# A change to a kernel

A Trainium2 kernel in raw Bass. Each change is traced through the code before it is run; then its result is given, and at the end why.

## The inputs

From the reference program:

~~~python
D_MODEL = 1024
BATCH = 1
SEQ = 256
DEPTH = 1
CHUNK = 64
EPS = 1e-6
D_CONV = D_MODEL
CONV_K = 31
SSM_EXPAND = 2
D_INNER = SSM_EXPAND * D_MODEL
SSM_HEADDIM = 64
SSM_HEADS = D_INNER // SSM_HEADDIM
SSM_GROUPS = 4
SSM_HPG = SSM_HEADS // SSM_GROUPS
SSM_STATE = 128
SSM_CONV_K = 4
N_BRANCHES = 2
IN_GLU = 2 * D_CONV
IN_Z = D_INNER
IN_XBC = D_INNER + 2 * SSM_GROUPS * SSM_STATE
IN_DT = SSM_HEADS
IN_GATE = N_BRANCHES * D_MODEL
D_IN_PROJ = IN_GLU + IN_Z + IN_XBC + IN_DT + IN_GATE
MOE_GROUPS = 8
MOE_EXPERTS_PER_GROUP = 8
N_EXPERTS = MOE_GROUPS * MOE_EXPERTS_PER_GROUP
MOE_TOP_K = 2
D_FF_EXPERT = D_MODEL // 2
MOE_BLOCK = 128
DEPTH_2 = 2
MLA_HEADS = 8
MLA_NOPE = 64
MLA_ROPE = 32
MLA_QK = MLA_NOPE + MLA_ROPE
MLA_V = 64
MLA_Q_RANK = 384
MLA_KV_RANK = 256
ROPE_BASE = 10000.0
Q_BLOCK = 128
GLA_HEADS = 4
GLA_DK = 64
GLA_DV = 128
GLA_GATE_RANK = 16
GLA_TAU = 16.0
GLA_CHUNK = 64
S5_CH = 512
S5_GROUP = 16
S5_GROUPS = S5_CH // S5_GROUP
S5_STATE = 64
def setup_inputs(seed=0):
    out = dict(first_inputs(seed))
    for name, value in second_inputs(seed + 1).items():
        if name != "x":
            out[name + "_2"] = value
    return out
def setup_inputs(seed=0):
    import zlib
    import numpy as np
    out = dict(_drawn_inputs(seed))
    spreads = {}
    factors = {'norm1_g': 7.474,
     'cv_dw_b': 8.0,
     'cv_ln_g': 8.0,
     'cv_ln_b': 8.0,
     'ssm_conv_b': 8.0,
     'd_skip': 99.575,
     'ssm_norm_g': 8.0,
     'b_grp': 8.0,
     'b_er': 7.026,
     'norm1_g_2': 2.864,
     'mla_q_norm_g_2': 8.0,
     'mla_kv_norm_g_2': 8.0,
     'mla_q_head_g_2': 8.0,
     'mla_k_head_g_2': 8.0,
     'gla_b_gate_2': 2.951,
     'gla_out_g_2': 5.898,
     's5_lam_re_2': 64.0,
     's5_lam_im_2': 16.573,
     's5_b_re_2': 31.744,
     's5_b_im_2': 31.768,
     's5_c_re_2': 32.36,
     's5_c_im_2': 32.544,
     's5_log_dt_2': 21.202,
     's5_b_glu_2': 58.622,
     'gate_b_2': 8.0,
     'norm2_g_2': 4.143}
    for name, (base, spread) in spreads.items():
        noise = np.random.default_rng([zlib.crc32(name.encode()), seed]).standard_normal(out[name].shape)
        drawn = base * np.exp(spread * noise) if base else spread * noise
        out[name] = jnp.asarray(drawn.astype(out[name].dtype))
    for name, factor in factors.items():
        out[name] = (out[name] * factor).astype(out[name].dtype)
    return out
~~~

## The kernel

This version passes the check below. Parts that the changes do not touch are left out, as marked.

~~~python
from contextlib import ExitStack
import numpy as np
import concourse.bass as bass
from concourse import mybir
F32 = mybir.dt.float32
I32 = mybir.dt.int32
U32 = mybir.dt.uint32
F32R = mybir.dt.float32r
ALU = mybir.AluOpType
ACT = mybir.ActivationFunctionType
AX = mybir.AxisListType
D = 1024
T = 256
# ... lines 14 to 20 left out
NEXP = 64
# ... lines 22 to 33 left out
CONST = [("ident", 128), ("ones", 128), ("amask", 128), ("lmask", 128), ("before", 128), ("iota", 256), ("upto", 64),
         ("kthr", 8), ("shift", 1), ("m64", 64), ("first", 2), ("id32", 32), ("cos", 32), ("sin", 32), ("index", 1)]
ROWS = [("brt", 72), ("qhg0", 96), ("khg0", 96), ("qhg1", 96), ("khg1", 96)]
def offsets(table):
    at, out = 0, {}
    for name, width in table:
        out[name] = (at, width)
# ... lines 41 to 46 stand in the diff
    "mm_pt": ("mm_x", 24), "mm_spread": ("mm_rt", 2), "ginv": ("tail", 24), "mm_q": ("x_turned", 8),
    "cut_high": ("fallen", 32), "cut_low": ("pos", 2), "oc_high": ("logits", 1), "oc_low": ("dst", 2),
    "mid_mean": ("neg", 2), "mid_inverse": ("dv", 2), "out_half": ("group_sum", 2), "demodulated": ("asg", 2), "ff_high": ("high", 16), "ff_low": ("low", 16), "mm_ff": ("mm_tail", 24),
    "angle": ("ada_row", 12), "eb": ("exp", 32), "exped": ("ln1p", 1), "gate_ln": ("n1", 8), "nh": ("silu_c", 1), "w_high": ("silu_c", 9), "gelu": ("silu_c", 23), "glu": ("sg", 8),
    "groot": ("uc_high", 8), "gsq": ("xa", 24), "head_root": ("xt", 24), "mg_high": ("yc_high", 8), "n_high": ("z_high", 8), "hid_high": ("zg", 32),
    "at": ("centred", 8), "bc": ("col", 1), "branch": ("conv", 24), "fraction": ("dt", 1), "gate_in": ("gt", 4),
    "gqk": ("mod", 12), "h_mid": ("mu", 1), "h_out": ("n1_scaled", 8), "uc_sum": ("pads", 2), "head_sum": ("pads", 3), "expert_end0": ("par", 16), "expert_end1": ("x", 16), "expert_end2": ("const", 16), "hid_low": ("rest", 1), "hid_sq": ("taps", 8), "hid_sum": ("cs_parts", 1),
# ... lines 54 to 56 left out
class Line:
    def __init__(self, e, sem):
        self.e, self.sem, self.count, self.last = e, sem, {}, None
    def after(self, *results):
        for r in results:
            self.e.wait_ge(*r)
        if not results and self.last is not None:
            self.e.wait_ge(*self.last)
            self.last = None
        return self.e
    def done(self, ins, sem=None):
        sem = self.sem if sem is None else sem
        n = self.count[sem.name] = self.count.get(sem.name, 0) + 1
        ins.then_inc(sem, 1)
        self.last = (sem, n)
        return self.last
class Ring:
    def __init__(self, e, banks, named, emptied):
        self.e, self.banks, self.open, self.named, self.emptied = e, list(banks), set(), named, emptied
    def take(self, name):
        b = next(b for b in self.banks if b not in self.open)
        self.banks.remove(b)
        self.banks.append(b)
        self.open.add(b)
        self.named[name] = b
        if b in self.emptied:
            self.e.wait_ge(*self.emptied.pop(b))
        return b
    def until(self, b, sem, n):
        self.open.discard(b)
        self.emptied[b] = (sem, n)
class Kernel:
    def __init__(self, nc, ctx, a, out):
        self.nc, self.ctx, self.a, self.out = nc, ctx, a, out
        self.sems = {}
# ... lines 92 to 97 stand in the diff
        ro, rn = offsets(ROWS)
        self.par_t, self.const_t, self.rows_t = self.sb("par", [128, pn]), self.sb("const", [128, cn]), self.sb("rows", [128, rn])
        self.par = lambda name: self.par_t[:, po[name][0]:po[name][0] + po[name][1]]
        self.con = lambda name: self.const_t[:, co[name][0]:co[name][0] + co[name][1]]
        self.row = lambda name: self.rows_t[:, ro[name][0]:ro[name][0] + ro[name][1]]
        self.mod = self.sb("mod", [128, 48])
# ... lines 104 to 107 left out
            self.ring = first.enter_context(nc.sbuf_tensor("ring", [128, NSLOT, 4096], F32))
# ... lines 109 to 116 left out
        self.held, self.bank = {}, {}
    def sb(self, name, shape, dt=F32):
        return self.ctx.enter_context(self.nc.sbuf_tensor(name, shape, dt))
    def s(self, name):
        name = AFTER[name][0] if name in AFTER else name
        if name not in self.sems:
            self.sems[name] = self.ctx.enter_context(self.nc.semaphore(f"s_{name}"))
        return self.sems[name]
    def at(self, name, n):
        return self.s(name), AFTER[name][1] + n if name in AFTER else n
    def tiles(self, at, n):
        return self.ar[:, at:at + n, :]
    def flat(self, at, n):
        return self.ar[:, :, :].rearrange("p a b -> p (a b)")[:, at * 256:at * 256 + n]
# ... lines 131 to 138 left out
    def turn(self, e, out, x, n=128):
        return e.transpose(out, x, self.con("ident")[0:n, 0:n])
# ... lines 141 to 145 left out
    return w[128 * k0:128 * k1, c0:c1].rearrange("(k p) n -> p k n", p=128)
SQ = {"n1": 0, "h": 8, "moe": 16, "in0": 24, "cq0": 32, "ckv0": 35, "cq1": 37, "ckv1": 40}
# ... lines 148 to 153 stand in the diff
    o.done(o.after().activation(k.tiles(85 + g % 2, 1)[:, 0, :], x, ACT.Square), k.s("square"))
def token_sum(k, e, g, r, first, last):
    e.wait_ge(*k.at("square", g + 1))
    if first:
        e.wait_ge(*k.at("root", r))
    for tt in range(2):
        ins = e.matmul(k.pb[SUMS][:, tt:tt + 1], k.tiles(85 + g % 2, 1)[:, 0, 128 * tt:128 * tt + 128], k.con("ones")[:, 0:1],
                       start=(first and tt == 0), stop=(last and tt == 1))
    ins.then_inc(k.s("squared_sum"), 1)
def square_sum(k, e, g, r, first, last):
    e.wait_ge(*k.at("square", g + 1))
    if first and r:
        e.wait_ge(*k.at("root", r))
    e.matmul(k.pb[SUMS][:, 0:T], k.con("ones"), k.tiles(85 + g % 2, 1)[:, 0, :], start=first, stop=last).then_inc(k.s("squared_sum"), 1)
def added_square(k, o, name, m, x):
    at = ADDED[name]
# ... lines 170 to 175 left out
    at, sums = ADDED[name], k.tiles(89, 1)[:, 0, :]
# ... lines 177 to 180 left out
def added_sum(k, e, name):
    e.wait_ge(*k.at("square_added", 7 * ADDED[name] + 7))
    e.matmul(k.pb[SUMS][:, 0:T], k.con("ones"), k.tiles(89, 1)[:, 0, :], start=True, stop=True).then_inc(k.s("norm_sum"), 1)
# ... lines 184 to 189 left out
        before = m - 2 if (m - 2) % 4 else m - 3
# ... lines 191 to 198 left out
def group_product(k, e, g):
    e.wait_ge(*k.at("group_added", 3 * g + 3))
    e.wait_ge(*k.at("root", ROOT["y"] + g))
    e.matmul(k.pb[SUMS][:, 0:T], k.con("ones"), group_tile(k, 4 * g), start=True, stop=True).then_inc(k.s("group_summed"), 1)
def root(k, o, r, end, width):
    grouped = 0 <= r - ROOT["y"] < 4
    o.e.wait_ge(*(k.at("group_summed", end) if grouped else k.at("norm_sum", ADDED[end] + 1) if end in ADDED else k.at("squared_sum", end)))
    if r:
        o.e.wait_ge(*k.at("inverse", r))
    o.done(o.after().activation(k.tiles(87, 1)[:, 0, :], k.pb[SUMS][:, 0:T], ACT.Sqrt, scale=1.0 / width, bias=k.eps), k.s("root"))
def inverse_square(k, o, l):
    o.e.wait_ge(*k.at("norm_sum", ADDED[f"mid{l}"] + 1))
    inv = k.tiles(88, 1)[:, 0, :]
    o.done(o.after().tensor_scalar(inv, k.pb[SUMS][:, 0:T], 1.0 / D, k.eps, ALU.mult, ALU.add), k.s("mid_mean"))
# ... lines 213 to 221 left out
SPLIT = [("a", 0), ("b", 1), ("a", 1)] + [("x", n) for n in range(4)]
# ... lines 223 to 256 left out
def mixer_sp(k, e):
# ... lines 258 to 261 left out
    for n, (what, i) in enumerate(LOADS):
# ... lines 263 to 265 left out
        wide = 128 if what == "dt" else 512
        w = {"ada": a["w_ada"], "dt": a["w_dt"]}.get(what, w_in)
        e.dma_start(k.slot(n % 4, [128, 8, wide]), w_tile(w, 0, 8, c0, c0 + wide)).then_inc(k.s(f"slot{n % 4}"), 16)
# ... lines 269 to 278 left out
    e.dma_start(k.flat(33, 576).rearrange("p (k n) -> p k n", n=72), a["w_rt"].rearrange("(k p) n -> p k n", p=128)).then_inc(k.s("w_rt"), 16)
# ... lines 280 to 289 left out
        self.cs, self.dt, self.ex = sm[:, 0, :], sm[:, 1, :], sm[:, 2, :]
# ... lines 291 to 306 left out
        e.matmul(p, wh, both, start=first, stop=False)
        return e.matmul(k.pb[b][:, 0:T], wl, xh, start=False, stop=False)
    e.matmul(k.pb[b][:, 0:T], wl, xh, start=False, stop=False)
    return e.matmul(p, wh, both, start=False, stop=True)
# ... lines 311 to 344 left out
        ins = e.matmul(k.pb[b][:, i:4:2], k.scratch(17, 256)[:, 128 * i:128 * i + 128], k.con("first"), start=True, stop=True)
    ins.then_inc(k.s("ada_columns"), 1)
    ring.until(b, *k.at("mod", blk + 1))
def mixer_pe(k, e, emptied):
    m_ = Mix(k)
    n1, uc, xa, z = m_.n1, m_.uc, m_.xa, m_.z
    ring = Ring(e, [0, 1, 2, 3, 4, 5, 6], k.bank, emptied)
# ... lines 352 to 376 left out
        for kt in range(8):
# ... lines 378 to 399 left out
    b, ins = product(("dt", 0), mixer_slot(k, e, "dt", 0, [128, 8, 128]), 0)
# ... lines 401 to 412 left out
        b, ins = product(("f", n), w, 128 * (n % 4))
# ... lines 414 to 420 left out
        ins = k.turn(e, k.pb[b][:, 32 * i:32 * i + 32], x, 32)
# ... lines 422 to 481 left out
    e.matmul(k.pb[b][:, 0:T], k.con("ones"), k.tiles(90, 1)[:, 0, :], start=True, stop=True).then_inc(k.s("mean_sum"), 1)
# ... lines 483 to 496 left out
    moe = Moe(k)
# ... lines 498 to 525 left out
    e.matmul(k.pb[b][:, 0:72], k.con("ones"), moe.const, start=True, stop=True).then_inc(k.s("mm_rt"), 1)
# ... lines 527 to 556 left out
        for half in range(2):
# ... lines 558 to 567 left out
    for half in range(2):
# ... lines 569 to 586 left out
    o.done(o.after().activation(m_.ex, m_.ex, ACT.Exp, scale=-1.0))
    o.done(o.after().activation(m_.ea, k.par("alog"), ACT.Exp))
    o.done(o.after().activation(m_.ex, m_.ex, ACT.Ln, bias=1.0), k.s("ln1p"))
# ... lines 590 to 698 left out
def mixer_ve(k, e, o):
    m_ = Mix(k)
    n1, uc, xa, z, g, ut, xt = m_.n1, m_.uc, m_.xa, m_.z, m_.g, m_.ut, m_.xt
    cs, dt, ex, rest, col = m_.cs, m_.dt, m_.ex, m_.rest, m_.col
# ... lines 703 to 710 left out
        o.done(o.after().tensor_tensor(k.mod[:, c0:c0 + 4], k.pb[k.bank["mod", blk]][:, 0:4], k.par("bada")[:, c0:c0 + 4], ALU.add), k.s("mod"))
# ... lines 712 to 723 left out
        for half in range(2):
# ... lines 725 to 754 left out
    for m in range(24):
        j = m % 3
        e.wait_ge(*k.at("xt", m + 1))
        more = 4 + m // 4 < len(SPLIT)
# ... lines 759 to 778 left out
        o.done(o.after().tensor_tensor_scan(cs[:, s], k.con("ones"), ex[:, s], 0.0, ALU.mult, ALU.add))
# ... lines 780 to 871 left out
    moe = Moe(k)
# ... lines 873 to 899 left out
def mixer_po(k, e):
    e.wait_ge(*k.at("mod", 4))
    e.dma_start(k.rows_t[:, :], k.a["rows"].partition_broadcast(128).squeeze(1)).then_inc(k.s("rows"), 16)
    e.wait_ge(*k.at("mod", 8))
    e.wait_ge(*k.at("rows", 16))
    e.dma_start(k.shift.rearrange("(m q) -> q m", q=128), k.mod[:, 24:32], allow_slow_non_contiguous=True).then_inc(k.s("rows"), 16)
# ... lines 906 to 911 left out
        self.at, self.f = 0, k.flat(8, 1280)
        pair = lambda n: self.new(2 * n).rearrange("p (t n) -> p t n", t=2)
        self.lg = pair(72)
        self.gm, self.em, self.em2, self.gi, self.ei, self.ei2, self.oh8, self.el, self.el2 = (pair(8) for _ in range(9))
        self.pr = pair(64)
        self.neg, self.ssum, self.gif, self.eif, self.eif2, self.dv, self.ex = (self.new(2) for _ in range(7))
# ... lines 918 to 931 left out
        self.ht = k.flat(6, 512).rearrange("p (f n) -> p f n", f=4)
        self.yb = k.flat(24, 1024)
# ... lines 934 to 938 left out
QUADS = NEXP // 4
# ... lines 940 to 943 left out
GAINED = 2
# ... lines 945 to 948 left out
    where, at = HOMES[n % MATRICES]
# ... lines 950 to 970 left out
def in_sections(k, e, quad, count, q):
    with e.If(count > 4 * q - NEAR):
        quad(q)
        e.wait_ge(*k.at("combined", q + 1))
# ... lines 975 to 983 left out
        for half in range(2):
# ... lines 985 to 1023 left out
def moe_pe(k, e, emptied):
    v = Moe(k)
    emptied[SUMS] = k.at("root", ROOT["h"] + 1)
    ring = Ring(e, [0, 1, 2, SUMS], k.bank, emptied)
    ones = k.con("ones")
    lg = ring.take(("lg", 0))
    e.wait_ge(*k.at("logits", 1))
    for tt in range(2):
        ins = k.turn(e, k.pb[lg][:, 72 * tt:72 * tt + 72], v.rl[0:72, 128 * tt:128 * tt + 128], 72)
    ins.then_inc(k.s("logits_turned"), 1)
    ring.until(lg, *k.at("lg", 3))
    for tt in range(2):
        for half in range(2):
# ... lines 1037 to 1041 left out
    for tt in range(2):
        b = ring.take(("place", tt))
        e.wait_ge(*k.at("asg", tt + 1))
        pairs = [(k.con("before"), v.asg[:, tt, :])] + [(ones, v.asg[:, 0, :])] * tt
        k.group(e, k.pb[b][:, 0:64], pairs).then_inc(k.s("place"), 1)
        ring.until(b, *k.at("pos", tt + 1))
    more = 6
    k.bank["count", 0] = more
    e.wait_ge(*emptied.pop(more))
    k.group(e, k.pb[more][0:64, 0:1], [(v.asg[:, i, :], ones[:, 0:1]) for i in range(2)]).then_inc(k.s("counted"), 1)
    def count_more(step):
        p = k.pb[more]
        e.wait_ge(*k.at("blocks", step))
        if step == 1:
            e.matmul(p[0:64, 2:5], k.con("upto")[0:64, :], v.nb, start=True, stop=True)
            e.matmul(p[0:64, 5:8], ones[0:64, 0:64], v.nb, start=True, stop=True).then_inc(k.s("counted"), 1)
        elif step == 2:
            e.matmul(p[0:64, 8:9], k.con("upto")[0:64, :], v.pick[:, 0:1], start=True, stop=True)
            e.matmul(p[0:64, 9:10], ones[0:64, 0:64], v.pick[:, 1:2], start=True, stop=True).then_inc(k.s("counted"), 1)
        else:
            e.matmul(p[0:1, 10:10 + NMORE], k.con("index")[0:64, :], v.cmp, start=True, stop=True)
            e.matmul(p[:, PLACES:PLACES + 64], ones[0:64, :], v.dg, start=True, stop=True).then_inc(k.s("counted"), 1)
            emptied[more] = k.at("dst", 2)
# ... lines 1065 to 1067 left out
    def combine(q):
        if q == 0:
            for b in range(3, 7):
# ... lines 1071 to 1080 stand in the diff
            e.wait_ge(*k.at("nt", 4))
        e.wait_ge(*k.at("sel", q + 1))
        def gather(half):
# ... lines 1084 to 1090 left out
        if q:
            gather(1)
            if q < QUADS:
# ... lines 1094 to 1118 left out
        b = ring.take(("ht", q))
# ... lines 1120 to 1122 left out
        ins.then_inc(k.s("h_turned"), 1)
        ring.until(b, *k.at("ht", q + 1))
        e.wait_ge(*k.at("ht", q + 1))
# ... lines 1126 to 1137 stand in the diff
        if q >= QUADS:
            combine(q)
    kept = {}
    all_quads(k, e, lambda q: (kept.update(emptied) if q == QUADS else None, quad(q)), lambda: combine(QUADS - 1))
    emptied.update(kept)
    e.wait_ge(*emptied.pop(SUMS))
    for m in range(8):
        emptied[3 + m // 2] = k.at("h_moe", m + 1)
    e.wait_ge(*emptied.pop(GAINED))
    emptied[GAINED] = k.at("normed_sum", 1)
# ... lines 1148 to 1155 stand in the diff
    e.wait_ge(*k.at("inverse", ROOT["h"]))
    o.done(o.after().activation(v.root, k.pb[SUMS][:, 0:2], ACT.Sqrt, scale=1.0 / D, bias=k.eps), k.s("root"))
# ... lines 1158 to 1163 left out
    for tt in range(2):
        e.wait_ge(*k.at("neg", tt + 1))
        o.done(o.after().activation(v.junk[:, tt, :], v.lg[:, tt, 0:8], ACT.Exp, bias=v.neg[:, tt:tt + 1], accum_out=v.ssum[:, tt:tt + 1]), k.s("group_sum"))
        e.wait_ge(*k.at("dv", tt + 1))
        o.done(o.after().activation(v.ex[:, tt:tt + 1], v.dv[:, tt:tt + 1], ACT.Exp), k.s("ex"))
    def quad(q):
# ... lines 1170 to 1174 left out
        o.done(o.after().activation(v.hs, k.pb[k.bank["h", 2 * q]][:, :], ACT.Silu), k.s("silu_h"))
        e.wait_ge(*k.at("sw_turned", q + 1))
# ... lines 1177 to 1191 stand in the diff
    o.done(o.after().activation(k.tiles(87, 1)[:, 0, :], k.tiles(89, 1)[:, 0, :], ACT.Sqrt, scale=1.0 / D, bias=k.eps), k.s("root"))
def moe_sum(k, m):
    return k.pb[3 + m // 2][:, 256 * (m % 2):256 * (m % 2) + 256]
def moe_ve(k, e, o):
    v = Moe(k)
    iota, lg = k.con("iota"), v.lg
    e.wait_ge(*k.at("rows", 16))
    e.wait_ge(*k.at("mm_rt", 1))
    o.done(o.after().tensor_tensor(v.brt, k.pb[k.bank["const", 0]][:, 0:72], k.row("brt"), ALU.add), k.s("lg"))
    o.done(e.tensor_tensor(k.misc[:, 20:28], k.par("fg"), k.par("n1g0"), ALU.mult))
    o.done(e.tensor_tensor(squared_gain(k), k.par("fg"), k.par("fg"), ALU.mult))
    e.wait_ge(*k.at("root", ROOT["h"] + 1))
    o.done(e.reciprocal(v.inv, v.root), k.s("inverse"))
    both = range(2)
# ... lines 1206 to 1208 left out
    t = [o.done(e.scalar_tensor_tensor(lg[:, tt, :], k.pb[k.bank["lg", 0]][:, 72 * tt:72 * tt + 72], v.inv[:, tt:tt + 1], v.brt, ALU.mult, ALU.add), k.s("lg")) for tt in both]
    t = [o.done(o.after(t[tt]).max(v.gm[:, tt, :], lg[:, tt, 0:8])) for tt in both]
    t = [o.done(o.after(t[tt]).max_index(v.gi[:, tt, :].bitcast(U32), v.gm[:, tt, :], lg[:, tt, 0:8])) for tt in both]
    t = [o.done(o.after(t[tt]).tensor_copy(v.gif[:, one[tt]], v.gi[:, tt, 0:1].bitcast(U32))) for tt in both]
    t = [o.done(o.after(t[tt]).tensor_scalar(v.oh8[:, tt, :], iota[:, 0:8], v.gif[:, one[tt]], None, ALU.is_equal)) for tt in both]
    t = [o.done(o.after(t[tt]).tensor_tensor(v.pr[:, tt, :].rearrange("p (g n) -> p g n", n=8), lg[:, tt, 8:72].rearrange("p (g n) -> p g n", n=8),
                                             v.oh8[:, tt, :].unsqueeze(2).to_broadcast([128, 8, 8]), ALU.mult)) for tt in both]
# ... lines 1216 to 1237 left out
    for tt in both:
        e.wait_ge(*k.at("place", tt + 1))
        p = k.pb[k.bank["place", tt]][:, 0:64].unsqueeze(1).to_broadcast([128, 2, 64])
        u.append(o.done(e.tensor_tensor(v.ppr[:, tt, :, :], v.oh[:, tt, :, :], p, ALU.mult), k.s("pos")))
# ... lines 1242 to 1246 left out
    def weights():
        e.wait_ge(*k.at("group_sum", 2))
        e.wait_ge(*k.at("ex", 2))
        t = [o.done(o.after().scalar_tensor_tensor(v.ssum[:, one[tt]], v.ex[:, one[tt]], 1.0, v.ssum[:, one[tt]], ALU.add, ALU.mult)) for tt in both]
        t = [o.done(o.after(t[tt]).reciprocal(v.wt[:, tt, 0:1], v.ssum[:, one[tt]])) for tt in both]
        for tt in both:
            o.done(o.after(t[tt]).tensor_tensor(v.wt[:, tt, 1:2], v.wt[:, tt, 0:1], v.ex[:, one[tt]], ALU.mult))
    def count_more(step):
# ... lines 1255 to 1269 left out
        elif step == 2:
# ... lines 1271 to 1281 left out
            o.done(o.after().tensor_scalar(v.bs, v.bs, float(BLKROWS), k.con("shift")[0:64, :], ALU.mult, ALU.add))
            o.done(o.after().tensor_scalar(v.dg, k.con("ident")[0:64, 0:64], v.bs, None, ALU.mult), k.s("blocks"))
        else:
            o.done(o.after().tensor_scalar(k.tab[0:1, 0:NMORE], p[0:1, 10:10 + NMORE], float(NEXP - 1), None, ALU.min), k.s("table"))
            o.done(e.tensor_copy(k.tab[0:1, NMORE:NMORE + 1], v.most[0:1, :]), k.s("table"))
            b = p[:, PLACES:PLACES + 64].unsqueeze(1).to_broadcast([128, 2, 64])
# ... lines 1288 to 1295 left out
    def quad(q):
# ... lines 1297 to 1309 left out
        for half in range(2):
# ... lines 1311 to 1314 left out
            shift = v.shift[:, 4 * half:4 * half + 4].unsqueeze(2).to_broadcast([128, 4, 128])
# ... lines 1316 to 1332 left out
        if q:
            e.wait_ge(*k.at("mm_2", 2 * q))
        o.done(o.after().tensor_copy(v.ht.rearrange("p f n -> p (f n)"), k.pb[k.bank["ht", q]][:, :]), k.s("ht"))
        if q == 0:
            count_more(3)
        e.wait_ge(*k.at("mm_2", 2 * q + 2))
        if q:
            e.wait_ge(*k.at("combined", q))
# ... lines 1341 to 1350 stand in the diff
    summed = k.tiles(89, 1)[:, 0, :]
    o.done(o.after().tensor_tensor(summed, k.pb[GAINED][:, 0:T], inv, ALU.mult))
    o.done(o.after().tensor_tensor(summed, summed, inv, ALU.mult), k.s("normed_sum"))
    o.done(e.tensor_copy(final_norm(k), inv))
def final_norm(k):
    return k.tiles(92, 1)[:, 0, :]
# ... lines 1357 to 1363 stand in the diff
         ("gq1", None, 288, 128, "ac"),
         ("su0", (2096, 2608), 128, 128, "ac"), ("su1", None, 256, 128, "ac"), ("su2", None, 384, 128, "ac"), ("gr3", None, 0, 128, "ac"),
# ... lines 1366 to 1368 left out
         ("lr", (1696, 2096), 0, 16, "ve"), ("gr0", None, 16, 128, "ac"), ("gr1", None, 144, 128, "ac"), ("gr2", None, 272, 128, "ac")]
UNITS += [(f"gate{m}", (2736 + 128 * m, 3248 + 128 * m) if m % 4 == 0 else None, 128 * (m % 4), 128, "ac") for m in range(24)]
AT = {u[0]: i for i, u in enumerate(UNITS)}
NUNIT = len(UNITS)
# ... lines 1373 to 1380 left out
class Units:
    def __init__(self, parts, behind=0):
        self.parts, self.behind, self.asked, self.n = parts, behind, 0, 0
    def more(self, count):
        self.asked += count
        while self.n < self.asked - self.behind:
            self.n += next(self.parts)
    def settle(self):
        while self.n < self.asked:
            self.n += next(self.parts)
    def upto(self, name):
        self.asked = max(self.asked, AT[name] + 1)
        while self.n <= AT[name]:
            self.n += next(self.parts)
# ... lines 1395 to 1397 left out
for _s in range(4):
    PHASES += [(_p, _s) for _p in ("score", "mask", "exp", "prob", "turn_p", "keep_p")]
# ... lines 1400 to 1406 stand in the diff
    for step, tiles in enumerate(TILES):
        if leading:
            units.more(tiles)
        main(*PHASES[2 * step])
        first_branch(step)
        space(*SPACE[step])
        if not leading:
            units.more(tiles)
# ... lines 1415 to 1421 stand in the diff
class Layer:
    def __init__(self, k, l):
# ... lines 1424 to 1427 left out
        self.gv = k.flat(37, 1024).rearrange("p (t n) -> p t n", t=2)
        self.gate = [k.tiles(at, 1)[:, 0, :] for at in (*range(41, 57), *range(20, 25), 91, 92, 89)]
        self.kpe = k.misc[:, 192:256].rearrange("p (t n) -> p t n", t=2)
        self.lr = k.tiles(89, 1)[:, 0, :]
        self.qt = k.scratch(0, 2048).rearrange("p (h n) -> p h n", h=8)
        self.kt = k.scratch(8, 2048).rearrange("p (h n) -> p h n", h=8)
# ... lines 1434 to 1436 left out
        self.v = k.flat(65, 1024).rearrange("p (t h n) -> p t h n", t=2, h=8)
# ... lines 1438 to 1445 left out
        self.at = k.scratch(17, 512).rearrange("p (b n) -> p b n", b=2)
        self.gsq = k.scratch(20, 1024).rearrange("p (h n) -> p h n", h=4)
        self.groot, self.ginv = k.scratch(24, 256), k.scratch(0, 256)
        self.bt = [k.flat(57 + 2 * i, 512).rearrange("p (t n) -> p t n", t=4) for i in range(2)]
        self.ct = [k.flat(61 + 2 * i, 512).rearrange("p (s n) -> p s n", s=16) for i in range(2)]
        buf = [k.flat(69 + 2 * i, 512).rearrange("p (q n) -> p q n", q=2) for i in range(8)]
# ... lines 1452 to 1455 left out
        names = ("lr", "st", "a", "b", "kr", "r", "th", "dn", "e", "s1", "sh", "re", "im", "m2", "cr", "ci", "u", "w")
# ... lines 1457 to 1463 left out
        self.both = [both_halves(k, 56 + m if m < 24 else m - 24, 24 + m) for m in range(32)]
        self.relu, self.hsq = k.tiles(80, 2), k.tiles(82, 2)
def unit_place(v, name):
# ... lines 1467 to 1470 left out
    return {"kpe0": v.kpe[:, 0, :], "kpe1": v.kpe[:, 1, :], "gv0": v.gv[:, 0, :], "gv1": v.gv[:, 1, :], "lr": v.lr[0:16, :]}[name], None
# ... lines 1472 to 1475 left out
def cut_high(k, o, l, b):
# ... lines 1477 to 1479 left out
    o.e.wait_ge(*k.at("mm_branch", 24 * l + 8))
    s = shape[0] // 2
    for half in range(2):
# ... lines 1483 to 1486 left out
    for half in range(2):
# ... lines 1488 to 1498 left out
    half, kb = divmod(j - 10, 4)
# ... lines 1500 to 1513 left out
def layer_sp(k, e, l, slots):
    a = k.a
    slots.l = l
    if l:
        slots.free = [("ff_low", 2 * NSPLIT * l - 2), ("ff_low", 2 * NSPLIT * l)] + 2 * [("mm_ff", 72 * l)]
    def columns(name, i):
        at = AT[name]
        c0, c1 = UNITS[at][1]
        last = next((n for n in range(at + 1, NUNIT) if UNITS[n][1]), NUNIT) - 1
        slots.load(e, name, i, [128, 8, c1 - c0], w_tile(a["w_in_2"][l], 0, 8, c0, c1), unit_done(l, last))
    def branch(br, i, used):
        name = BRANCHES[br][0]
        slots.load(e, name, i, [128, 4, 1024], w_tile(a[name][l], 0, 4, 0, 1024), used)
# ... lines 1527 to 1534 left out
    columns("lr", 2)
# ... lines 1536 to 1538 left out
    columns("gate8", 2)
    columns("gate12", 1)
    slots.load(e, "glu", 0, [128, 4, 512], w_tile(a["s5_w_glu_2"][l], 0, 4, 0, 512), ("mm_glu", 4 * l + 4))
# ... lines 1542 to 1550 stand in the diff
        else:
            e.wait_ge(*k.at("ff_low", 2 * (NSPLIT * l + j - 1)))
        e.dma_start(k.slot(j % 2, [128, 8, 512]), ff_source(a, l, j)).then_inc(k.s(f"ff_raw{j % 2}"), 16)
def layer_pe(k, e, l, emptied_by):
    v = Layer(k, l)
    n = v.n
    ring, s5_ring, mla_ring = (Ring(e, banks, k.bank, emptied_by) for banks in ([0, 1], [2, 3], [5, 6, 7]))
    def landed(name, shape):
        i, count = k.held[l, name]
        e.wait_ge(*k.at(f"layer_slot{i}", count))
        return k.slot(i, shape)
    def unit_parts():
# ... lines 1563 to 1568 stand in the diff
                    e.wait_ge(*k.at("gh", 8 * l + j + 1))
                    ins = e.matmul(k.pb[b][0:wide, 0:T], w[:, j, at:at + wide], v.gh[:, j, :], start=(j == 0), stop=(j == 7))
                ins.then_inc(k.s("mm_unit"), 1)
# ... lines 1572 to 1578 left out
            if i == NLEAD:
                for j in range(8):
                    e.wait_ge(*k.at("n_in", 8 * l + j + 1))
                    ins = e.matmul(k.pb[b][0:wide, 0:T], w[:, j, at:at + wide], n[:, j, :], start=(j == 0), stop=(j == 7))
            elif name[:-1] in ("kpe", "gv"):
                ts = slice(128 * int(name[-1]), 128 * int(name[-1]) + 128)
                ins = k.group(e, k.pb[b][:, 0:wide], [(n[:, j, ts], w[:, j, at:at + wide]) for j in range(8)])
            else:
                ins = k.group(e, k.pb[b][0:wide, 0:T], [(w[:, j, at:at + wide], n[:, j, :]) for j in range(8)])
# ... lines 1588 to 1591 left out
    units = Units(unit_parts())
    def project(tt, hb, what):
        ts, at = slice(128 * tt, 128 * tt + 128), 4 * l + 2 * tt + hb
# ... lines 1595 to 1626 left out
        for kt in range(step // 2 + 1):
# ... lines 1628 to 1642 left out
    def main(phase, i):
        if phase == "sums":
            e.wait_ge(*k.at("root", ROOT[f"cq{l}"]))
            e.wait_ge(*k.at("square", SQ[f"ckv{l}"] + 2))
            for n in range(5):
                e.matmul(k.pb[SUMS][:, 0:T] if n < 3 else k.pb[SUMS][:, T:2 * T], k.con("ones"), v.lsq[:, n, :], start=n in (0, 3),
                         stop=n in (2, 4)).then_inc(k.s("squared_sum"), 1)
# ... lines 1650 to 1751 left out
        both = [s5_ring.take(("s5_in", 16 * l + 2 * u + q)) for q in range(2)]
        both = sorted(both)
# ... lines 1754 to 1769 left out
    def space(step, u):
# ... lines 1771 to 1777 left out
        elif step == "last" and u == 2:
# ... lines 1779 to 1784 left out
    def branch(br, m, ring):
        name, x = BRANCHES[br][0], (v.oa, v.ob, v.oc)[br]
        w, at = None if br == 2 else landed(name, [128, 4, 1024]), 24 * l + 8 * br + m
        e.wait_ge(*k.at(("oa", "ob", "oc")[br], (4 * l + 4, 2 * l + 2, l + 1)[br]))
        b = ring.take(("branch", at))
        if br == 2:
            wl, wh = (as_parts(k, s, CUTS[0][3]) for s in CUTS[0][1:3])
            c = slice(128 * m, 128 * m + 128)
            for i in range(4):
                e.wait_ge(*k.at("cut_low", 2 * l + i // 2 + 1))
                e.wait_ge(*k.at("oc_low", 4 * l + i + 1))
                e.matmul(k.pb[b][:, 0:T], wh[:, i, c], v.oc_high[:, i, :], start=(i == 0), stop=False)
                e.matmul(k.pb[b][:, 0:T], wl[:, i, c], v.oc_high[:, i, :], start=False, stop=False)
                ins = e.matmul(k.pb[b][:, 0:T], wh[:, i, c], v.oc_low[:, i, :], start=False, stop=(i == 3))
            ins.then_inc(k.s("mm_branch"), 1)
            ring.until(b, *k.at("branch", at + 1))
            return
        k.group(e, k.pb[b][:, 0:T], [(w[:, i, 128 * m:128 * m + 128], x[:, i, :]) for i in range(4)]).then_inc(k.s("mm_branch"), 1)
        ring.until(b, *k.at("branch", at + 1))
    def first_branch(step):
        for m in first_branch_of(step):
# ... lines 1806 to 1816 stand in the diff
        for kt in range(8):
            xl, xh = x(kt)
# ... lines 1819 to 1822 left out
            ins = e.matmul(k.pb[b][:, 0:T], wh[:, kt, c0:c0 + 128], xl, start=False, stop=(last and kt == 7))
        ins.then_inc(k.s("mm_ff"), 1)
    for j in range(10):
        e.wait_ge(*k.at("ff_low", 2 * (NSPLIT * l + j + 1)))
        for i in range(4):
            m = 4 * j + i
            b = wide.take(("ff", 72 * l + m))
            if j < 2:
                halved_product(b, j, i, lambda kt: (v.mgl[:, kt, :], v.mgh[:, kt, :]), True, True, "mg_low", 8 * l)
                wide.until(b, *k.at("h_mid", 8 * l + m + 1))
            else:
# ... lines 1834 to 1839 left out
                wide.until(b, *k.at("hid_sum", 32 * l + m - 7))
# ... lines 1841 to 1843 left out
    for half in range(2):
        bs = [wide.take(("ff2", 8 * l + 4 * half + i)) for i in range(4)]
        for kb in range(4):
            j = 10 + 4 * half + kb
            e.wait_ge(*k.at("ff_low", 2 * (NSPLIT * l + j + 1)))
            e.wait_ge(*k.at("hid_low", 32 * l + 8 * kb + 8))
            wl, wh = halves(k, j, [8, 512])
            for i in range(4):
# ... lines 1852 to 1856 left out
                if kb == 3:
                    m = 4 * half + i
                    wide.until(bs[i], *k.at("h_out", 8 * l + m + 1))
    if l:
        for n in range(4):
            b = wide.take(("out", n))
# ... lines 1863 to 1875 left out
def ff_high(k, o, l, j):
    raw, (low, high) = ff_raw(k, o.e, l, j), halves(k, j, [8, 512])
    if j >= 2:
        o.e.wait_ge(*k.at("mm_ff", 72 * l + FF_GROUPS[j - 2]))
    elif j == 1:
        o.e.wait_ge(*k.at("ff_low", 2 * (NSPLIT * l + 1)))
        o.e.wait_ge(*k.at("mm_branch", 24 * l + 24))
    else:
        o.e.wait_ge(*k.at("ob", 2 * l + 2))
    for i in range(2):
        o.done(o.e.activation(high[:, 4 * i:4 * i + 4, :], raw[:, 4 * i:4 * i + 4, :], ACT.Copy), k.s("ff_high"))
def ff_low(k, o, l, j):
    raw, (low, high) = ff_raw(k, o.e, l, j), halves(k, j, [8, 512])
    for i in range(2):
        o.e.wait_ge(*k.at("ff_high", 2 * (NSPLIT * l + j) + i + 1))
        o.done(o.e.tensor_tensor(low[:, 4 * i:4 * i + 4, :], raw[:, 4 * i:4 * i + 4, :], high[:, 4 * i:4 * i + 4, :].bitcast(F32), ALU.subtract), k.s("ff_low"))
# ... lines 1892 to 1945 left out
def layer_ac(k, e, o, l):
# ... lines 1947 to 1951 left out
        for i, (name, cols, at, wide, on) in enumerate(UNITS):
# ... lines 1953 to 1969 left out
    units = Units(unit_parts(), behind=1)
    def main(phase, i):
# ... lines 1972 to 1976 left out
        elif phase == "roots":
            e.wait_ge(*k.at("squared_sum", SQ[f"ckv{l}"] + 2))
# ... lines 1979 to 2021 left out
    def angle(u):
        if u >= 2:
            e.wait_ge(*k.at("scanned", 8 * l + u - 1))
        for q in range(2):
            o.done(e.activation(v.sn[u % 2][:, q, :], k.con("iota"), ACT.Identity, scale=v.p["ph"][:, 2 * u + q:2 * u + q + 1]), k.s("angle"))
# ... lines 2027 to 2030 left out
        o.done(o.after(t).activation(s, s, ACT.Sin, scale=6.283185))
        o.done(e.activation(c, c, ACT.Sin, scale=-6.283185, bias=k.quarter), k.s("waves"))
# ... lines 2033 to 2035 left out
    def space(step, u):
# ... lines 2037 to 2042 left out
        elif step == "out" and u < 7:
            table(u + 1)
# ... lines 2045 to 2051 stand in the diff
                o.done(e.activation(v.sg[:, m, :], k.pb[k.bank["glu", 4 * l + m]][:, 0:T], ACT.Sigmoid, bias=k.par(f"s5bg{l}")[:, m:m + 1]), k.s("glu"))
# ... lines 2053 to 2063 stand in the diff
    for j in range(NSPLIT):
        if j == 0:
            ff_high(k, o, l, 1)
        elif j < NSPLIT - 1:
            ff_high(k, o, l, j + 1)
# ... lines 2069 to 2106 left out
def out_tile(k, n):
    return k.flat(4 * (n // 2), 1024)[:, 512 * (n % 2):512 * (n % 2) + 512]
def layer_ve(k, e, o, l):
# ... lines 2110 to 2117 left out
    def unit_parts():
        for i, (name, cols, at, wide, on) in enumerate(UNITS):
# ... lines 2120 to 2126 left out
                    o.done(e.tensor_copy(to, acc[0:16, 0:T] if name == "lr" else acc[:, 0:wide]), k.s("unit_ve"))
            yield 1
    units = Units(unit_parts(), behind=1)
# ... lines 2130 to 2246 left out
                        o.done(e.tensor_tensor_scan(v.bc[:, n, s], k.con("ones")[:, 0:64], v.x[:, n, s], 0.0, ALU.mult, ALU.add),
                               k.s("bc") if (n, c) == (1, 3) else None)
# ... lines 2249 to 2309 left out
    def scan(u):
        s, c = v.sn[u % 2], v.cs[u % 2]
        o.after()
        done = []
        for z, w in ((v.sx, v.pr), (v.sy, v.pi)):
            for q in range(2):
                mg = p["mag"][:, 2 * u + q:2 * u + q + 1].to_broadcast([128, 256])
                t = o.done(e.tensor_tensor_scan(z[:, q, :], mg, w[:, q, :], 0.0, ALU.mult, ALU.add))
            done.append(t)
# ... lines 2319 to 2327 left out
    def space(step, u):
# ... lines 2329 to 2338 left out
        elif step == "last" and u == 0:
            s5_y(3)
        elif step == "last" and u == 2:
# ... lines 2342 to 2344 left out
    crb, cib = (p[n].unsqueeze(2).to_broadcast([128, 16, 32]) for n in ("cr", "ci"))
    wide = [b.rearrange("p q n -> p (q n)").rearrange("p (s n) -> p s n", s=16) for b in (v.pr, v.pi, v.sx)]
    o.done(o.after().tensor_tensor(wide[0], v.ct[1], cib, ALU.mult))
    o.done(e.tensor_tensor(wide[1], v.ct[0], cib, ALU.mult))
    t1 = o.done(e.tensor_tensor(wide[2], v.ct[1], crb, ALU.mult))
    t2 = o.done(e.tensor_tensor(v.ct[0], v.ct[0], crb, ALU.mult))
    o.done(o.after(t1).scalar_tensor_tensor(v.ct[1], wide[1], -1.0, wide[2], ALU.mult, ALU.subtract), k.s("s5_c"))
    o.done(o.after(t2).tensor_tensor(v.ct[0], v.ct[0], wide[0], ALU.subtract), k.s("s5_c"))
    def branch(br, m):
        at = 24 * l + 8 * br + m
        acc, g = k.pb[k.bank["branch", at]][:, 0:T], v.gate[8 * br + m]
        e.wait_ge(*k.at("mm_branch", at + 1))
        after_unit(k, e, l, f"gate{8 * br + m}")
        if br == 0:
            o.done(e.tensor_tensor(v.mg[:, m, :], acc, g, ALU.mult), k.s("branch"))
        else:
            t = o.done(e.tensor_tensor(v.tmp[:, m % 2, :], acc, g, ALU.mult), k.s("branch"))
            o.done(o.after(t).tensor_tensor(v.mg[:, m, :], v.mg[:, m, :], v.tmp[:, m % 2, :], ALU.add), k.s("mg"))
    def first_branch(step):
        for m in first_branch_of(step - 1):
            branch(0, m)
    weave(units, main, space, first_branch)
    first_branch(len(TILES))
# ... lines 2368 to 2374 stand in the diff
    for m in range(5):
        branch(1, m)
# ... lines 2377 to 2382 stand in the diff
            mg_low(m - 1)
    mg_low(7)
# ... lines 2385 to 2391 left out
    for j in range(NSPLIT):
        if j == 0:
            ff_low(k, o, l, 1)
        elif j == 2:
            n_low(7)
            add_square(k, o, f"mid{l}", 7)
            ff_low(k, o, l, 3)
        elif j < NSPLIT - 1:
            if j == 4:
                inv = inverse_square(k, o, l)
            ff_low(k, o, l, j + 1)
# ... lines 2403 to 2443 left out
def layer_po(k, e, l):
    v = Layer(k, l)
    e.wait_ge(*(k.at("mm_ff", 72) if l else k.at("h_moe", 1)))
    e.memset(k.flat(57, 2048), 0.0).then_inc(k.s("s5_zero"), 1)
# ... lines 2448 to 2460 left out
def build(nc, a, out):
    with ExitStack() as ctx:
        k = Kernel(nc, ctx, a, out)
        with nc.Block() as block:
            @block.sync
            def _(e):
# ... lines 2467 to 2469 left out
                e.wait_ge(*k.at("mm_2", 2 * QUADS))
# ... lines 2471 to 2474 left out
            def _(e):
                emptied_by = {}
# ... lines 2477 to 2522 left out
    for name, (at, width) in offsets(PAR)[0].items():
        table[:cols[name].shape[0], at:at + width] = cols[name]
    line = np.zeros((1, sum(w for _, w in ROWS)), np.float32)
    for name, (at, width) in offsets(ROWS)[0].items():
# ... lines 2527 to 2563 left out
~~~

## The check

Each version is built for the chip and then run in the instruction-level simulator with its race detector on. The run must end, and the outputs must be finite and agree with the reference within bounds. A version can fail by a data race, a semaphore race, a deadlock, NaN or inf, wrong values, a read of memory that it has not written, or a refusal by the build. The simulator fills memory that was never written with NaN and refuses most reads of bytes that still belong to an earlier tile.

## Change 1, to the kernel above

~~~diff
--- before.py
+++ after.py
@@ -41,6 +41,7 @@
         at += width
     return out, at
 AFTER = {
+    "last_low": ("ex", 2), "squares_added": ("lg", 3),
     "gss": ("hg", 9), "st": ("logits_turned", 1), "mm_state": ("place", 2),
     "mm_branch": ("ada_columns", 12), "mm_gate": ("ada_rows", 12), "mm_glu": ("cb", 4), "mm_in": ("cs_row", 16), "mm_inner": ("dt_turned", 1),
     "mm_intra": ("mean_sum", 1), "mm_ket": ("mixed", 32), "mm_kv": ("mm_a", 8), "mm_o": ("mm_b", 8), "mm_out": ("mm_dt", 1), "mm_outer": ("mm_f", 32),
@@ -92,6 +93,7 @@
         single = [ctx.enter_context(nc.psum_tensor(f"pb{i}", [128, 512], F32)) for i in range(2)]
         self.pair = ctx.enter_context(nc.psum_tensor("pb2", [128, 2, 512], F32))
         self.pb = single + [self.pair[:, i, :] for i in range(2)] + [ctx.enter_context(nc.psum_tensor(f"pb{i}", [128, 512], F32)) for i in range(4, 8)]
+        self.pb += [x[:, T:2 * T] for x in self.pb[0:2]]
         self.h = self.sb("h", [128, NK, T])
         po, pn = offsets(PAR)
         co, cn = offsets(CONST)
@@ -148,6 +150,7 @@
 ADDED = {"ln": 0, "mid0": 1, "in1": 2, "mid1": 3}
 ROOT = {"n1": 0, "y": 1, "ln": 5, "h": 6, "moe": 7, "in0": 8, "cq0": 9, "ckv0": 10, "in1": 11, "cq1": 12, "ckv1": 13}
 SUMS = 7
+UPPER = 8
 def square(k, o, x, g):
     if g >= 2:
         o.e.wait_ge(*k.at("squared_sum", g - 1))
@@ -1071,10 +1074,13 @@
                 e.wait_ge(*emptied.pop(b))
         e.wait_ge(*k.at("swt", q + 1))
         e.wait_ge(*k.at("y_low", q + 1))
-        e.wait_ge(*k.at("y_high", q + 1))
         for m in range(8):
+            if m == 4:
+                e.wait_ge(*k.at("y_high", q + 1))
             ins = e.matmul(moe_sum(k, m), v.yb[:, 128 * m:128 * m + 128], v.swt, start=(q == 0 and m % 2 == 0), stop=(q >= QUADS - 1 and m % 2 == 1),
                            skip_group_check=(q >= QUADS))
+            if (q, m) == (QUADS - 1, 3):
+                ins.then_inc(k.s("half_combined"), 1)
         ins.then_inc(k.s("combined"), 1)
     def quad(q):
         if q == 0:
@@ -1126,12 +1132,13 @@
         yb = [ring.take(("yb", 2 * q + c)) for c in range(2)]
         for half in range(2):
             w = [matrix(NUMBER[q, 2, j], half, 4) for j in range(4)]
-            for m in range(2):
-                kt = 2 * half + m
-                for c in range(2):
-                    for j in range(4):
-                        ins = e.matmul(k.pb[yb[c]][32 * j:32 * j + 32, :], v.ht[:, kt, 32 * j:32 * j + 32], w[j][:, kt, 512 * c:512 * c + 512],
-                                       start=(kt == 0), stop=(kt == 3))
+            last = q == QUADS - 1 and half == 1
+            for kt, c in [(2 * half + m, c) for c in range(2) for m in range(2)] if last else [(2 * half + m, c) for m in range(2) for c in range(2)]:
+                for j in range(4):
+                    ins = e.matmul(k.pb[yb[c]][32 * j:32 * j + 32, :], v.ht[:, kt, 32 * j:32 * j + 32], w[j][:, kt, 512 * c:512 * c + 512],
+                                   start=(kt == 0), stop=(kt == 3))
+                if last and (kt, c) == (3, 0):
+                    ins.then_inc(k.s("last_low"), 1)
             ins.then_inc(k.s("mm_2"), 1)
         ring.until(yb[0], *k.at("y_low", q + 1))
         ring.until(yb[1], *k.at("y_high", q + 1))
@@ -1148,8 +1155,9 @@
     e.wait_ge(*k.at("root", ROOT["moe"]))
     for m in range(8):
         e.wait_ge(*k.at("square", SQ["moe"] + 2 * m + 2))
-        e.matmul(k.pb[SUMS][:, 0:T], k.con("ones"), moe_square(k, m), start=(m == 0), stop=(m == 7))
-        e.matmul(k.pb[GAINED][:, 0:T], squared_gain(k)[:, m:m + 1].to_broadcast([128, 128]), moe_square(k, m), start=(m == 0), stop=(m == 7)).then_inc(k.s("squared_sum"), 2)
+        e.matmul(k.pb[GAINED][:, 0:T], squared_gain(k)[:, m:m + 1].to_broadcast([128, 128]), moe_square(k, m), start=(m == 0), stop=(m == 7)).then_inc(k.s("squared_sum"), 2 if m < 7 else 1)
+    e.wait_ge(*k.at("squares_added", 1))
+    e.matmul(k.pb[SUMS][:, 0:T], k.con("ones"), moe_square(k, 8), start=True, stop=True).then_inc(k.s("squared_sum"), 1)
 def moe_ac(k, e, o):
     v = Moe(k)
     e.wait_ge(*k.at("squared_sum", SQ["moe"]))
@@ -1177,15 +1185,13 @@
         if q:
             e.wait_ge(*k.at("combined", q))
         o.done(o.after().activation(v.swt, k.pb[k.bank["swt", q]][:, 0:256], ACT.Copy), k.s("swt"))
-        e.wait_ge(*k.at("mm_2", 2 * q + 2))
+        e.wait_ge(*(k.at("last_low", 1) if q == QUADS - 1 else k.at("mm_2", 2 * q + 2)))
         o.done(o.after().activation(v.yb[:, 0:512], k.pb[k.bank["yb", 2 * q]][:, :], ACT.Copy), k.s("y_low"))
     all_quads(k, e, lambda q: (o.after() if q == QUADS else None, quad(q)))
     o.last, o.sem = None, k.s("ac_layers")
     o.done(e.activation(k.misc[:, 4:5], k.eps, ACT.Sqrt))
     for m in range(8):
         e.wait_ge(*k.at("h_moe", m + 1))
-        if m >= 4:
-            e.wait_ge(*k.at("squared_sum", SQ["moe"] + 2 * m - 6))
         e.activation(moe_square(k, m), k.h[:, m, :], ACT.Square).then_inc(k.s("square"), 2)
     root(k, o, ROOT["moe"], SQ["in0"] + 8, D)
     e.wait_ge(*k.at("normed_sum", 1))
@@ -1341,10 +1347,22 @@
         o.done(o.after().tensor_copy(v.yb[:, 512:1024], k.pb[k.bank["yb", 2 * q + 1]][:, :]), k.s("y_high"))
     all_quads(k, e, lambda q: (o.after() if q == QUADS else None, quad(q)))
     o.last, o.sem = None, k.s("ve_layers")
-    e.wait_ge(*k.at("combined", QUADS))
+    e.wait_ge(*k.at("half_combined", 1))
     o.after()
     gain, gh = k.misc[:, 20:28], Layer(k, 0).gh
-    t = [o.done(e.scalar_tensor_tensor(k.h[:, m, :], moe_sum(k, m), k.mod[:, 40 + m:41 + m], k.h[:, m, :], ALU.mult, ALU.add), k.s("h_moe")) for m in range(8)]
+    t = []
+    for m in range(8):
+        if m == 4:
+            e.wait_ge(*k.at("combined", QUADS))
+        t.append(o.done(e.scalar_tensor_tensor(k.h[:, m, :], moe_sum(k, m), k.mod[:, 40 + m:41 + m], k.h[:, m, :], ALU.mult, ALU.add), k.s("h_moe")))
+    added = [moe_square(k, 8), moe_square(k, 9)]
+    s = [None, None]
+    for m in range(2, 8):
+        e.wait_ge(*k.at("square", SQ["moe"] + 2 * m + 2))
+        if s[m % 2]:
+            o.after(s[m % 2])
+        s[m % 2] = o.done(e.tensor_tensor(added[m % 2], added[m % 2] if m > 3 else moe_square(k, m - 2), moe_square(k, m), ALU.add))
+    o.done(o.after(s[1]).tensor_tensor(added[0], added[0], added[1], ALU.add), k.s("squares_added"))
     for m in range(8):
         o.done(o.after(t[m]).tensor_scalar(gh[:, m, :], k.h[:, m, :], gain[:, m:m + 1], None, ALU.mult), k.s("gh"))
     inv = inverse(k, o, ROOT["moe"])
@@ -1357,7 +1375,7 @@
 def squared_gain(k):
     return k.misc[:, 200:208]
 def moe_square(k, m):
-    return k.flat(16 + m % 4, 256)
+    return k.flat(65 + m, 256)
 NLEAD = 2
 UNITS = [("cq0", (0, 512), 0, 128, "ve"), ("cq1", None, 128, 128, "ve"), ("cq2", None, 256, 128, "ac"), ("ckv0", None, 384, 128, "ac"),
          ("ckv1", (512, 928), 0, 128, "ac"), ("kpe0", None, 128, 32, "ve"), ("kpe1", None, 128, 32, "ve"), ("gq0", None, 160, 128, "ac"),
@@ -1400,7 +1418,7 @@
 PHASES += [(_p, 0) for _p in ("intra", "inside", "ket", "state", "st", "inner", "inner_kept", "outer", "outer_kept", "gsq", "gss", "groot", "ginv", "ob")]
 SPACE = [("make", _u) for _u in range(3)] + [(_p, _u) for _u in range(8) for _p in ("demod", "scan", "out")] + [("last", _u) for _u in range(3)]
 PHASES += [("rest", 0)] * (2 * len(SPACE) - len(PHASES))
-TILES = [2, 2, 2, 3, 2, 1, 1, 3, 2, 1, 1, 1, 0, 1, 2, 2, 1, 1, 1, 1, 1, 2, 1, 0, 1, 1, 1, 1, 1, 0]
+TILES = [2, 2, 2, 3, 2, 1, 1, 3, 2, 1, 1, 1, 0, 1, 2, 2, 1, 1, 1, 1, 1, 2, 1, 0, 1] + [0] * 5
 FIRST_BRANCH = [0] * 23 + [1, 1, 1, 1, 2, 2, 0]
 def weave(units, main, space, first_branch, settled=False, leading=False):
     units.upto("kpe1")
@@ -1415,7 +1433,7 @@
         main(*PHASES[2 * step + 1])
         if settled:
             units.settle()
-    units.upto("gate23")
+    units.upto("gate19")
 def first_branch_of(step):
     at = sum(FIRST_BRANCH[:step])
     return range(at, at + FIRST_BRANCH[step]) if step >= 0 else range(0)
@@ -1542,9 +1560,9 @@
     columns("gate16", 3)
     columns("gate20", 2)
     branch(0, 1, ("mm_branch", 24 * l + 24))
+    branch(1, 3, ("mm_branch", 24 * l + 16))
+    branch(2, 0, ("mm_branch", 24 * l + 24))
     slots.load(e, "raw", 3, [128, 8, 512], ff_source(a, l, 0), ("ff_low", 2 * (NSPLIT * l + 1)))
-    branch(1, 2, ("mm_branch", 24 * l + 16))
-    branch(2, 0, ("mm_branch", 24 * l + 24))
     for j in range(1, NSPLIT):
         if j < 3:
             e.wait_ge(*k.at(*slots.free[j % 2]))
@@ -1563,6 +1581,10 @@
         for i, (name, cols, at, wide, on) in enumerate(UNITS):
             if cols:
                 w = landed(name, [128, 8, cols[1] - cols[0]])
+            if name == "lr":
+                for at in (0, 1):
+                    emptied_by[UPPER + at] = emptied_by[at]
+                ring.banks = [x for at in ring.banks for x in (at, UPPER + at)]
             b = ring.take(("unit", l, i))
             if i < NLEAD:
                 for j in range(8):
@@ -1806,11 +1828,16 @@
             branch(0, m, ring)
     weave(units, main, space, first_branch, leading=True)
     emptied_by[4] = k.at("s5_y", 4 * l + 4)
-    wide = Ring(e, [0, 1, 2, 3, 4, 5, 6], k.bank, emptied_by)
+    wide = Ring(e, [2, 3, 4, 5, 6, 0, 1], k.bank, emptied_by)
     ring = wide
     for br in (1, 2):
         for m in range(8):
+            if (br, m) == (1, 5):
+                for b in (UPPER, UPPER + 1):
+                    e.wait_ge(*emptied_by.pop(b))
             branch(br, m, wide)
+        if br == 1:
+            units.upto("gate23")
     def halved_product(b, j, i, x, first, last, late=None, late_from=0):
         wl, wh = halves(k, j, [8, 512])
         c0 = 128 * i
@@ -2045,7 +2072,7 @@
         elif step == "last" and u == 1:
             gelu(3)
         elif step == "last" and u == 2:
-            units.upto("gate23")
+            units.upto("gate19")
             e.wait_ge(*k.at("scanned", 8 * l + 8))
             for m in range(4):
                 e.wait_ge(*k.at("mm_glu", 4 * l + m + 1))
@@ -2053,11 +2080,12 @@
     e.wait_ge(*k.at("s5_phase", l + 1))
     angle(0)
     weave(units, main, space, lambda step: None, settled=True)
-    ff_high(k, o, l, 0)
     e.wait_ge(*k.at("oc", l + 1))
     for m in range(4):
         o.done(e.activation(v.oc_high[:, m, :], v.oc[:, m, :], ACT.Copy), k.s("oc_high"))
     cut_high(k, o, l, 0)
+    units.upto("gate23")
+    ff_high(k, o, l, 0)
     for m in range(8):
         e.wait_ge(*k.at("mg", 16 * l + 8 + m + 1))
         o.done(e.activation(v.mgh[:, m, :], v.mg[:, m, :], ACT.Copy), k.s("mg_high"))
@@ -2368,7 +2396,6 @@
     def mg_low(m):
         e.wait_ge(*k.at("mg_high", 8 * l + m + 1))
         o.done(e.tensor_tensor(v.mgl[:, m, :], v.mg[:, m, :], v.mgh[:, m, :].bitcast(F32), ALU.subtract), k.s("mg_low"))
-    ff_low(k, o, l, 0)
     for m in range(4):
         e.wait_ge(*k.at("oc_high", 4 * l + m + 1))
         o.done(e.tensor_tensor(v.oc_low[:, m, :], v.oc[:, m, :], v.oc_high[:, m, :].bitcast(F32), ALU.subtract), k.s("oc_low"))
@@ -2377,6 +2404,8 @@
     cut_low(k, o, l, 0)
     for m in range(5, 8):
         branch(1, m)
+    units.upto("gate23")
+    ff_low(k, o, l, 0)
     for m in range(8):
         branch(2, m)
         if m:
~~~

### Trace

1. Hunks in order.
 - `AFTER`: `last_low` aliases `ex` from 2, `squares_added` aliases `lg` from 3.
 - `self.pb += ...`: indices 8 and 9 are columns 256:512 of PSUM banks 0 and 1. `UPPER = 8`.
 - `combine`: the `y_high` wait moves to m=4; new semaphore `half_combined`.
 - Second expert product: last half ordered by c, with a `last_low` increment.
 - MoE norm: GAINED sums stay on PE, the SUMS input is pre-added on VE.
 - `moe_ac`: waits `last_low`; square-buffer waits removed.
 - `moe_ve`: h update in two halves, squares added.
 - `moe_square`: tiles 16..19 become 65+m.
 - `TILES` and `gate19`: four units leave the weave.
 - SP: branch 1 goes to slot 3, before raw ff 0.
 - PE units: the ring becomes four half-bank entries from `lr` on.
 - PE wide ring reordered, upper guards at (1,5), `gate23` after branch 1.
 - AC and VE: `ff_high`/`ff_low` 0 move behind `gate23`.

2. Aliases. `ex` gets two AC increments (tt=0,1), so `k.at("last_low", 1)` is 3 and PE makes the third. The VE wait in `weights()` needs 2. The call site of `weights()` is left out, so its order against the PE increment rests on that unseen line. `lg` gets 1 for `brt` plus 2, and VE makes the fourth; `squares_added` is 4. Both counts agree. Any further alias onto these two in lines 54 to 56 is left out.

3. `last_low`. For the last q and half 1 the order is (2,0),(3,0),(2,1),(3,1). Bank `yb[0]` is complete after (3,0), and matmuls complete in program order by the Trainium skill's TensorE page. AC then reads `yb[0]` while PE writes `yb[1]`, a different bank. The earlier reader of `v.yb` is covered by the `combined` wait. Closed.

4. `combine`. m=0..3 read `yb` columns 0..511, which `y_low` covers; m=4..7 read 512..1023, after `y_high`. `half_combined` fires at m=3, when banks 3 and 4 are finished (`3 + m // 2`). VE reads banks 3 and 4 while PE fills 5 and 6, then waits `combined`. Is a bank shared here? No; the cut lies on a bank boundary.

5. Squares. AC raises `square` by 2 per tile. VE at m=2 waits 16+6, which covers tiles 0 and 2 because AC is in order. Sums: added[0] = 0+2+4+6, added[1] = 1+3+5+7. The last add waits s[1], issued after s[0] on the same counter. `squared_sum` gains 7*2+1+1 = 16, reaching 32, which is the root's `SQ["in0"] + 8`. The SUMS matmul has `start=True`, after the `root` wait. Every square now has its own tile, so the removed AC wait guards nothing.

6. Tiles 65..74. `layer_po` clears `k.flat(57, 2048)`, tiles 57..64, so 65 is untouched. `v.v` is 65..68 and `buf` starts at 69. The printed VE work after this passes through `inverse(k, o, ROOT["moe"])`, behind squared_sum 32. Expert matrix homes and the remaining Pool lines are left out; the printed lines show no clash.

7. Unit count. The old `TILES` sums to 39, the new to 35, so `gate20` to `gate23` are postponed. `upto("kpe1")` asks for 7; 7+35 = 42. PE, AC and VE each call `upto("gate23")` later. VE does branch 1 and then the gates; PE does the same; AC first needs `oc` and the cuts.
 Is there a cycle through raw ff 0 in slot 3? It waits for mm_branch 24l+16, which PE reaches without `ff_high` 0. Branch 1 in slot 3 follows gates 16..19. `gate20` stays in slot 2, which no printed load refills before it is used. No cycle.

8. Half-bank ring. At `lr` both banks must have entries in `emptied_by`; `until` after each unit would give them (lines 1588 to 1591 are left out). If banks stand as [0,1], the list becomes [0,8,1,9]. Units from `lr` on are at most 256 columns, so they fit. Bytes are disjoint.

9. Can PE write entry 8 while entry 0 is read? `lr` is taken in 0 and signals `mm_unit`. VE then runs `tensor_copy(to, acc[0:16, 0:T])` on the lower half of bank 0. PE next takes 8 for `gr0`; `take` waits only on `emptied_by[8]`, the copy of bank 0's earlier release. That was due before `lr` was written and says nothing about `lr`'s copy.
 So eight accumulating matmuls into columns 256:512 of bank 0, all partitions, are unordered with VE's read of columns 0:256, partitions 0..15. Both touch quadrant 0.

10. Middle trip: `gr1` in 1, `gr2` in 9, `gate0` in 0, `gate1` in 8. At `gate1`, `emptied_by[8]` is the evacuation of `gr0`. Nothing waits for AC's read of `gate0` in bank 0. Likewise `take` of 0 for `gate0` waits for `lr`'s copy, not for `gr0`'s read in the upper half. Every pair repeats the pattern until `gate19`. `Ring.open` and `emptied` are keyed by entry, so 0 and 8 never see one another.

11. Does byte disjointness excuse it? The Trainium skill's PSUM page states that two engines on one bank and quadrant at once raise a collision even at disjoint columns, and that guards must be by bank and quadrant. The check counts a PSUM bank conflict among races. The kernel's `roots` phase waits for `SQ[f"ckv{l}"] + 2` before its roots, which keeps AC off SUMS while PE writes columns T:2T. A `start=True` in the upper half also clears written bits of the whole bank, but the lower group is finished, so values survive.

12. Hand-over to the wide ring. Order [2,3,4,5,6,0,1] puts branch 1 m=5 on bank 0. The `(1, 5)` wait pops 8 and 9 first, so both halves are empty there. The postponed gates find `ring = wide` through the closure and use whole banks. This part holds.

13. Weighing. Arithmetic, semaphore counts and the moved loads hold in the printed lines. The fault met first is the half-bank ring: PE writes one half of bank 0 or 1 while VE or AC evacuates the other, with nothing ordering them, from `lr`/`gr0` of the first layer on. If conflicts were judged only by overlapping bytes, the version would come through with right values. Forecast: a PSUM bank conflict, reported as a race.

Verdict before the run: it fails with a data race (chance of passing: 42 in 100).

### Result

The version failed with a data race.

~~~text
PsumBankConflict: PSUM bank conflict (core 0): DVE READ(pb0) and the earlier PE WRITE(pb0) both use PSUM bank 0, partitions 0-31, and nothing orders them: the earlier instruction is PE instruction #4457 and engine DVE is only synchronized with PE instructions through #4449.
Prior Instruction I-8862 :  PE Matmult out=[dt.float32@pb0_set+256:[[512, 128], [1, 256]]] in=[dt.float32@ar_set+1792:[[23808, 128], [1, 256]], dt.float32@ring_set+11008:[[24576, 128], [1, 128]]] start_tensor_calc=False stop_tensor_calc=True tile_size=(128, 128) tile_position=(0, 0)  update:S[s_mm_unit]++1
Current Instruction I-16759 : DVE TensorCopy wait:S[s_mm_unit]>=19 out=[dt.float32@ar_set+22784:[[23808, 16], [1, 256]]] in=[dt.float32@pb0_set:[[512, 16], [1, 256]]]  update:S[s_unit_ve]++1
~~~

## Trying a fix

Step 9 found it: PE #4457, the last `gr0` matmul at `pb0_set+256`, against DVE's `lr` copy, ordered only through #4449. Whole-bank entries order both. The same block's `for at in (0, 1)` also shifts `lr`'s weight columns by one; the `(1, 5)` guard goes too.

~~~diff
--- before.py
+++ after.py
@@ -1582,8 +1582,4 @@
             if cols:
                 w = landed(name, [128, 8, cols[1] - cols[0]])
-            if name == "lr":
-                for at in (0, 1):
-                    emptied_by[UPPER + at] = emptied_by[at]
-                ring.banks = [x for at in ring.banks for x in (at, UPPER + at)]
             b = ring.take(("unit", l, i))
             if i < NLEAD:
@@ -1833,7 +1829,4 @@
     for br in (1, 2):
         for m in range(8):
-            if (br, m) == (1, 5):
-                for b in (UPPER, UPPER + 1):
-                    e.wait_ge(*emptied_by.pop(b))
             branch(br, m, wide)
         if br == 1:
~~~

With two whole-bank entries, each `take` waits for the last evacuation of the whole bank, as in the passing kernel. The early steps keep their old counts. In steps 27 and 28 each branch product waits only for a branch that VE consumes at that step, so no cycle appears. The postponed gates, reordered wide ring and early squares stay. Left-out slot and tile homes could still hide a second fault behind the first. Chance of passing: 77 in 100.

The patched version passed the check.

The run confirms the whole-bank release; the patched version was not run on a chip. It cures the race, giving up the half-bank overlap. `self.pb += [x[:, T:2 * T] for x in self.pb[0:2]]` and `UPPER = 8` remain, unused. The column slip was never tested alone. The forecast's "a branch that VE consumes at that step" is false for m=4: it waits for m=2, which VE consumes in step 26.

## Why change 1 failed

The rule comes from the Trainium skill's PSUM page: two engines on one bank and quadrant at the same time collide even at disjoint columns, so a release must cover every part of the bank that lies in that quadrant. Before the change, one ring entry per bank made each PE write wait for that bank's last reader. On a chip an overlap in time would raise `PSUM_COLLISION` and mostly corrupt the read. That was not run.

The second fault lay in the same block and was hidden by the race. In Python a `for` statement's variable belongs to the enclosing function and keeps its last value, so `at` left the loop as 1 instead of the 0 that `lr` has in `UNITS`.

The trace in hindsight. The forecast was right. Step 9 decided it: the `take` of entry 8 "says nothing about `lr`'s copy". Step 11 supplied the bank rule.

Recounted: 7 + 35 = 42 units, squares 16 to 32, tiles 65 to 74. Step 8's guess that the ring stood as [0,1] is borne out, since `lr` sits in `pb0` and the write in its upper half. The doubt in step 13 about judging only overlapping bytes is settled: the simulator checks banks.

Step 13's "Arithmetic, semaphore counts and the moved loads hold in the printed lines" missed one printed line, `for at in (0, 1):`, which overwrites the column offset. So even with conflicts judged by bytes alone, `lr` would have been computed from columns 1 to 16 in place of 0 to 15, and right values could not be counted on.

Steps 2, 6 and 8 leaned on left-out lines; the patched version keeps the aliases, the square tiles, the postponed gates and the new wide order, and passes with them. The further pairs of step 10 never reached a report of their own, and the upper waits of step 12 went with the half entries.

To carry over. When a change splits a PSUM bank into separately released parts, check whether two engines can access the parts at the same time in the same quadrant, reads and writes alike. If they can, something must order the two accesses, even at disjoint columns; a release kept per part does not. Check also that no inserted loop reuses a name that later lines still read.
